# A change to a kernel

A Trainium2 kernel in raw Bass. Each change is traced through the code before it is run; then its result is given, and at the end why.

## The inputs

From the reference program:

~~~python
D_MODEL = 1024
BATCH = 1
SEQ = 256
DEPTH = 2
DEC_BATCH = 8
DEC_SEQ = 1
PAST_LEN = 2048
PAGE_SIZE = 128
N_LAYERS_A = (DEPTH + 1) // 2
N_LAYERS_B = DEPTH // 2
DN_HEADS = 8
DN_DK = 128
DN_DV = 128
DN_QK_W = DN_HEADS * DN_DK
DN_V_W = DN_HEADS * DN_DV
CONV_WIDTH = 4
CONV_CH = 2 * DN_QK_W + DN_V_W
CHUNK = 64
POOL_WINDOWS = (2, 4, 8, 16)
POOL_GROUPS = len(POOL_WINDOWS)
POOL_W = D_MODEL
POOL_GW = POOL_W // POOL_GROUPS
POOL_BUF = max(POOL_WINDOWS) - 1
N_MEM = 256
X_HEADS = 4
X_DH = 128
X_W = X_HEADS * X_DH
D_FF = 2816
N_EXPERTS = 8
TOP_K = 2
D_FF_EXPERT = 3584
A_IN_W = CONV_CH + DN_V_W + 2 * DN_HEADS + X_W
A_MIX_W = DN_V_W + X_W
B_IN_W = POOL_W + X_W
B_MIX_W = POOL_W + X_W
EPS = 1e-6
kernel_name = "hybrid_deltanet_pool_memxattn_decode_step"
_drawn_inputs = setup_inputs
def setup_inputs(seed: int = 0) -> dict:
    key = jax.random.key(seed)
    ks = iter(jax.random.split(key, 40))
    def nrm(shape, scale):
        return jax.random.normal(next(ks), shape, jnp.float32) * scale
    def gain(shape):
        return 1.0 + nrm(shape, 0.1)
    na, nb = N_LAYERS_A, N_LAYERS_B
    return {
        'x_prompt': nrm((BATCH, SEQ, D_MODEL), 1.0),
        'x_sample': nrm((DEC_BATCH, DEC_SEQ, D_MODEL), 1.0),
        'state_dn': nrm((na, DEC_BATCH, DN_HEADS, DN_DK, DN_DV), 0.1),
        'state_dn_conv': nrm((na, DEC_BATCH, CONV_WIDTH - 1, CONV_CH), 1.0),
        'state_pool': nrm((nb, DEC_BATCH, POOL_BUF, POOL_W), 1.0),
        'cache_mem_k': nrm((DEPTH, DEC_BATCH, N_MEM, X_HEADS, X_DH), 1.0),
        'cache_mem_v': nrm((DEPTH, DEC_BATCH, N_MEM, X_HEADS, X_DH), 1.0),
        'mem_prompt': nrm((BATCH, N_MEM, D_MODEL), 1.0),
        'a_norm1': gain((na, D_MODEL)),
        'a_w_in': nrm((na, D_MODEL, A_IN_W), D_MODEL ** -0.5),
        'a_conv_w': nrm((na, CONV_WIDTH, CONV_CH), CONV_WIDTH ** -0.5),
        'a_a_log': jnp.log(jax.random.uniform(next(ks), (na, DN_HEADS), jnp.float32, 1.0, 16.0)),
        'a_dt_bias': -4.0 + nrm((na, DN_HEADS), 0.5),
        'a_o_norm': gain((na, DN_DV)),
        'a_w_out': nrm((na, A_MIX_W, D_MODEL), A_MIX_W ** -0.5),
        'a_norm2': gain((na, D_MODEL)),
        'a_ffn_wi': nrm((na, D_MODEL, 2 * D_FF), D_MODEL ** -0.5),
        'a_ffn_wo': nrm((na, D_FF, D_MODEL), D_FF ** -0.5),
        'b_norm1': gain((nb, D_MODEL)),
        'b_w_in': nrm((nb, D_MODEL, B_IN_W), D_MODEL ** -0.5),
        'b_pool_w': nrm((nb, POOL_GROUPS, POOL_GW, POOL_GW), POOL_GW ** -0.5),
        'b_pool_scale': gain((nb, POOL_W)),
        'b_w_out': nrm((nb, B_MIX_W, D_MODEL), B_MIX_W ** -0.5),
        'b_norm2': gain((nb, D_MODEL)),
        'b_router': nrm((nb, D_MODEL, N_EXPERTS), D_MODEL ** -0.5),
        'b_moe_wi': nrm((nb, N_EXPERTS, D_MODEL, 2 * D_FF_EXPERT), D_MODEL ** -0.5),
        'b_moe_wo': nrm((nb, N_EXPERTS, D_FF_EXPERT, D_MODEL), D_FF_EXPERT ** -0.5),
        'm_norm': gain((DEPTH, D_MODEL)),
        'm_w_k': nrm((DEPTH, D_MODEL, X_W), D_MODEL ** -0.5),
        'm_w_v': nrm((DEPTH, D_MODEL, X_W), D_MODEL ** -0.5),
        'final_norm': gain((D_MODEL,)),
    }
def setup_inputs(seed=0):
    import zlib
    import numpy as np
    out = dict(_drawn_inputs(seed))
    spreads = {}
    factors = {}
    for name, (base, spread) in spreads.items():
        noise = np.random.default_rng([zlib.crc32(name.encode()), seed]).standard_normal(out[name].shape)
        drawn = base * np.exp(spread * noise) if base else spread * noise
        out[name] = __import__('jax').numpy.asarray(drawn.astype(out[name].dtype))
    for name, factor in factors.items():
        out[name] = (out[name] * factor).astype(out[name].dtype)
    return out
~~~

## The kernel

This version passes the check below. Parts that the changes do not touch are left out, as marked.

~~~python
from contextlib import ExitStack
import numpy as np
import concourse.bass as bass
from concourse import mybir
F32 = mybir.dt.float32
F32R = mybir.dt.float32r
I32 = mybir.dt.int32
ALU = mybir.AluOpType
ACT = mybir.ActivationFunctionType
AX = mybir.AxisListType.X
P = 128
D = 1024
KD = D // P
SEQ, NS = 256, 8
T = SEQ + NS
H = 8
NCH = SEQ // P
CW = 4
CT = 24
PRE = CW - 1 + SEQ + CW * NS
ACTW = PRE - (CW - 1)
S0 = SEQ + CW - 1
XH = 4
# ... lines 24 to 32 left out
SG, SL = 3, 32
C = SG * SL
# ... lines 35 to 41 left out
ARENA = DRAW * DCH + DSET * 2 * DCH
WREG = 28672
# ... lines 44 to 51 left out
assert RSTART % UCH == 0 and RSTART % XCH == 0
UP_SEM = [0, 1, 2, 3, 4, 5, 6, 14, 7, 8, 9, 10, 11, 12, 13, 15]
LOADS = [3] * RDOWN + [2] * (RUP - RDOWN)
# ... lines 55 to 60 stand in the diff
    SPREADS += [("y", lv, 0)] + [("turn", lv - 1, 1)] * (lv > 1) + [("turn", 0, 0), ("turn", 0, 1)] * (lv == 1)
    SPREADS += [("spread", lv, 0)] * (lv < LV - 1) + [("y", lv, 1)]
    SPREADS += [("turn", lv, 0), ("spread", lv, 1)] * (lv < LV - 1)
ON_ACT = {step: i + 1 for i, step in enumerate(SPREADS)}
ROWS_OUT = [("spread", 0, 0), ("masked", 0, 0), ("spread", 0, 1), ("masked", 0, 1)]
for lv in range(1, LV):
# ... lines 67 to 79 left out
AOUT_BANK = [1, 0, 2, 3, 4, 5, 6, 7]
OUT_BANK = [0, 1] + [6, 7] * 3
OUT_ORDER = [6, 7, 4, 5, 8, 9, 10, 11, 2, 3, 0, 1]
OUT_NEED = [2, 3, 4, 5, 6, 6, 6, 6, 7, 8, 9, 10]
DENSE = [(kind, i) for kind, n, _, _ in KINDS for i in range(n)]
ND = len(DENSE)
AT = {c: n for n, c in enumerate(DENSE)}
WIDTH = {kind: w for kind, _, w, _ in KINDS}
SPLIT = {kind: x for kind, _, _, x in KINDS}
HALVED = [n for n, (kind, _) in enumerate(DENSE) if SPLIT[kind]]
TURN = {n: q for q, n in enumerate(HALVED)}
# ... lines 91 to 100 left out
GON = 64
# ... lines 102 to 104 left out
GN = GDT + H
def build(nc, ins, outs):
    ctx = ExitStack()
    with ctx:
# ... lines 109 to 113 left out
        gains = sb("gains", GN)
# ... lines 115 to 123 left out
        sb("weights", WREG + 32)
        def at(name, off, n, dt):
            return nc.alloc_sbuf_tensor_at(name, [P, n], dt, offset=base + 4 * off)
        ring = at("ring", 0, WREG, F32)
# ... lines 128 to 130 left out
        PP = [ctx.enter_context(nc.psum_tensor(f"PP{i}", [P, 1024], F32)) for i in range(4)]
        def bank(b):
            return PP[b // 2][:, (b % 2) * 512:(b % 2) * 512 + 512]
# ... lines 134 to 143 left out
        def cut(buf, at, n):
            return buf[:, at:at + n]
        arena = ARENA
# ... lines 147 to 153 left out
        meml = [at(f"meml{i}", arena + 4096 * i + 2048, 2048, F32R) for i in range(2)]
        cath = [at("cath0", arena, 12 * T, F32R)]
        catl = [at("catl0", arena + 12 * T, 12 * T, F32R)]
        hidh = at("hidh", arena, FT * T, F32R)
        hidl = at("hidl", arena + FT * T, FT * T, F32R)
        uh = [None, at("uh1", arena + 2 * FT * T, KD * T, F32R)]
        ul = [None, at("ul1", arena + 2 * FT * T + KD * T, KD * T, F32R)]
# ... lines 161 to 167 stand in the diff
        T64b = cut(ring, arena + 5280, 1024)
        T64 = [cut(ring, arena + 5280 + 512 * c, 512).rearrange("p (x j) -> p x j", j=64) for c in range(2)]
        GEN = 1056 + 3168 + 4 * 1024 + 648 + 8100
# ... lines 171 to 174 left out
        gen = gat_("gen", 0, GEN)
# ... lines 176 to 183 left out
        cat = cut(gen, 1056, 12 * T).rearrange("p (m c) -> p m c", m=12)
# ... lines 185 to 187 left out
        SC = 8968
        SCN = GEN - SC
        memT = cut(gen, 1056, KD * NM).rearrange("p (k t) -> p k t", k=KD)
        sq = cut(gen, SC, KD * T)
        rt = cut(gen, SC + 2112, 264)
# ... lines 193 to 213 left out
        Ub = [cut(gen, SC + 1024, 1024), cut(ubuf, 0, 1024)]
        vtok = [cut(gen, SC + 2048, 1024), cut(ring, 2048, 1024)]
        ktail = [cut(gen, SC + 3072, 1024), cut(gen, 0, 1024)]
        wrow = [cut(gen, 4224, 1024), cut(ubuf, 1024, 1024)]
        Sb = cut(gen, SC + 5840, 1024)
# ... lines 219 to 225 stand in the diff
        kq = cut(gen, DS, 128).rearrange("p (n c) -> p n c", c=2)
        v64 = cut(gen, DS + 128, 64)
        kqd = cut(gen, DS + 192, 64)
        t64 = cut(gen, DS + 256, 64)
        u64 = cut(gen, DS + 320, 64)
        qku = cut(gen, DS + 384, 64)
        krow = cut(gen, DS + 448, 128)
        kqrow = cut(gen, DS + 704, 128)
        own16 = cut(gen, DS + 1728, 16)
# ... lines 235 to 241 stand in the diff
        poolbuf = cut(gen, SC + 5240, KD * NS * PW)
        pbuf = [cut(gen, o, 2 * PCOL).rearrange("p (m c) -> p m c", m=2) for o in (SC + 5240, 5280)]
        pd = [cut(gen, o, 2 * T).rearrange("p (m c) -> p m c", m=2) for o in (SC + 7552, 8320)]
        pst = cut(ring, arena, 8 * 135)
# ... lines 246 to 272 left out
        first, far = (cut(gen, 6380 + 24 * i, 24) for i in range(2))
# ... lines 274 to 290 left out
        cG, cnG, cdl, ceG, ctail, ceGl, lnb = (cut(small, 328 + 16 * i, 16) for i in range(7))
# ... lines 292 to 304 left out
        def s(name):
            if name not in names:
                names[name] = sem(name)
            return names[name]
# ... lines 309 to 320 left out
        def dense_high(a, n):
            x, q = arrived(a, n), TURN[n]
            if q >= DSET:
                name, count = read_by(HALVED[q - DSET])
                a.wait_ge(s(name), count)
            a.activation(halves(n)[0], x, ACT.Copy).then_inc(s("d_hi"), 1)
        def dense_low(v, n):
            v.wait_ge(s("d_hi"), TURN[n] + 1)
            high, low = halves(n)
            v.tensor_tensor(low, draw[n % DRAW][:, 0:WIDTH[DENSE[n][0]]], high.bitcast(F32), ALU.subtract)\
                .then_inc(s("d_lo"), 1)
        def up_of(c):
            return cut(ring, (RSTART + c % RUP * UCH) % WREG, UCH)
        def down_of(j):
            return cut(ring, (RSTART + j * XCH) % WREG, XCH)
        def cache_of(x):
            return cut(ring, ARENA + x * 2048, 2048)
        def state_part(k, g):
            r = k // 2
# ... lines 340 to 346 stand in the diff
            return b.rearrange("p (x j) -> p x j", j=32)
        def heads128(b):
            return b.rearrange("p (x j) -> p x j", j=P)
        @block.sync
        def _(sp):
# ... lines 352 to 354 left out
            sp.dma_start(gains[:, :], ins["gains"]).then_inc(s("memory_loaded"), 16)
# ... lines 356 to 464 left out
            sp.wait_ge(s("state_stored0"), 32)
# ... lines 466 to 469 left out
        def _(pool):
# ... lines 471 to 488 left out
            for i in range(NST + 1):
                pool.wait_ge(s("ain_mm"), 9 + i)
                pool.dma_start(step_rows[i].rearrange("p (j n) -> p j n", j=4), zrow[0:C].unsqueeze(1).to_broadcast([C, 4, 256]))\
# ... lines 492 to 499 stand in the diff
                    ins_.then_inc(s("faded_late"), 1)
            pool.wait_ge(s("dl_dt"), H)
            for b in (Ub[0], Ub[1], *Yw):
                pool.memset(b, 0.0).then_inc(s("diag_zero"), 1)
# ... lines 504 to 512 stand in the diff
                    ins_ = pool.tensor_copy(heads128(Ub[c])[quad(b), :, quad(b)], heads32(TU[c][:, 0:HALF])[quad(b)])
                ins_.then_inc(s("dl_ud"), 1)
            def cols64(m0):
                return act[:, m0:m0 + H, S0:S0 + CW * (NS - 1) + 1:CW].rearrange("p x b -> p b x")
            def sample_columns():
# ... lines 518 to 520 left out
                pool.tensor_copy(v64.rearrange("p (b x) -> p b x", x=H), cols64(16)).then_inc(s("sd_in"), 1)
            def sample_blocks():
                pool.wait_ge(s("sd_in"), 1)
                for c in range(2):
                    for g in range(4):
# ... lines 526 to 562 stand in the diff
            pool.memset(diag_b, 0.0).then_inc(s("diag_zero"), 1)
            pool.dma_start(poolbuf, ins["poolbuf"]).then_inc(s("poolbuf_loaded"), 16)
# ... lines 565 to 599 left out
        def _(a):
            own = [0]
            def link(ins_):
                own[0] += 1
                ins_.then_inc(s("act_own"), 1)
                a.wait_ge(s("act_own"), own[0])
# ... lines 606 to 712 left out
            def decays(c):
                a.wait_ge(s("dl_neg"), c + 1)
                for x in range(H):
                    a.activation(DT[c][:, x * P:(x + 1) * P], DT[c][:, x * P:(x + 1) * P], ACT.Exp,
                                 bias=cnG[:, c * H + x:c * H + x + 1]).then_inc(s("dl_dt"), 1)
            def diagonal(lv, c):
                a.wait_ge(s("dl_tu"), 2 * lv + c + 1)
                a.activation(heads128(Ub[c])[quad(2), :, quad(2)], heads32(TU[c][:, 0:HALF])[quad(2)], ACT.Copy).then_inc(s("dl_ev"), 1)
            def y_blocks(lv, c):
# ... lines 722 to 724 left out
                ins_.then_inc(s("dl_ev"), 1)
            def turned(lv, c):
                a.wait_ge(s("dl_tr"), 2 * lv + c + 1)
                a.activation(UC[c], bank(4 - 2 * c)[:, HALF:2 * HALF], ACT.Copy).then_inc(s("dl_ev"), 1)
            for t in range(36):
                if t == 33:
                    a.wait_ge(s("dl_tok"), 1)
                    a.activation(vtok[0], PP[1][:, :], ACT.Copy).then_inc(s("dl_vt"), 1)
                    a.wait_ge(s("coef_dif"), 1)
                    for dst, src in ((ceG, cG), (ctail, cdl), (ceGl, cgt[:, 0:16]), (sgb[:, 0:64], sgt[:, 0:64])):
                        a.activation(dst, src, ACT.Exp).then_inc(s("coef_exp"), 1)
                    decays(0)
                if t == 34:
# ... lines 738 to 747 stand in the diff
                a_evict(t)
                if t % 2:
                    next_high(AT["a_in", t // 2])
# ... lines 751 to 796 left out
            def half(b, g):
                return b[:, g * 512:(g + 1) * 512]
            def faded(k, parts=(0, 1)):
                for i in parts:
                    g = groups(k)[i]
                    for q in range(4):
                        n = 16 * (k // 2) + 4 * q + g
                        ins_ = a.activation(state[:, n * P:(n + 1) * P], state[:, n * P:(n + 1) * P], ACT.Copy, scale=sgb[:, n:n + 1])
                    ins_.then_inc(s("faded"), 1)
            y_blocks(3, 0)
            turned(2, 1)
            a.wait_ge(s("sd_mm"), 1)
            a.activation(kqrow, bank(6)[:, 0:P], ACT.Copy).then_inc(s("sd_row"), 1)
            a.wait_ge(s("sd_rows"), 1)
            a.activation(krow, bank(7)[:, P:2 * P], ACT.Copy).then_inc(s("sd_row"), 1)
# ... lines 812 to 818 stand in the diff
            y_blocks(4, 1)
            def key_quads(c):
                for b in (2, 3):
                    a.activation(heads128(Ub[c])[quad(b), :, quad(b)], heads32(TU[c][:, HALF:2 * HALF])[quad(b)], ACT.Copy)
            def first_half(c):
                a.wait_ge(s("dl_tu"), 2 * (LV - 1) + c + 1)
                for b in range(2):
                    a.activation(T64[c][quad(b), :, quad(b)], heads32(TU[c][:, 0:HALF])[quad(b)], ACT.Copy)
            def pair_rows(c):
                a.wait_ge(s("dl_y"), 2 * (LV - 1) + c + 1)
                a.activation(Y64[c], bank(5 - 2 * c)[:, 0:HALF], ACT.Copy).then_inc(s("dl_ev"), 1)
            def lower_pairs(c):
                a.wait_ge(s("dl_z"), 2 * LV + c + 1)
                a.activation(T64[c][quad(1), :, quad(0)], heads32(bank(4 - 2 * c)[quad(1), 0:HALF]), ACT.Copy, scale=-1.0)\
                    .then_inc(s("dl_ev"), 1)
            def half_rows(c):
                a.wait_ge(s("dl_y"), 2 * LV + c + 1)
                a.activation(Y128[c][64:128], bank(5 - 2 * c)[64:128, :], ACT.Copy).then_inc(s("dl_ev"), 1)
            pair_rows(0)
# ... lines 838 to 892 stand in the diff
            a.wait_ge(s("state_stored1"), 32)
            dense_high(a, AT["a_out", 1])
            def residual_norm(i, last, b):
                for t in range(KD):
                    tiles_ = last(t)
# ... lines 898 to 900 left out
                    a.activation(uh[i - 1][:, t * T:(t + 1) * T], h[:, t, :], ACT.Copy, scale=gains[:, b + t:b + t + 1])\
                        .then_inc(s("m_hi"), 1)
                    a.activation(sq[:, t * T:(t + 1) * T], h[:, t, :], ACT.Square).then_inc(s("norm_sq"), 1)
# ... lines 904 to 1001 left out
        def _(v):
            own = [0]
            def link(ins_):
                own[0] += 1
                ins_.then_inc(s("dve_own"), 1)
                v.wait_ge(s("dve_own"), own[0])
            m_lo = [0]
# ... lines 1009 to 1038 left out
            def memory_out(g):
# ... lines 1040 to 1043 left out
                else:
                    half, x = (i - 4) // 2, i % 2
# ... lines 1046 to 1202 left out
            def heads(b):
                return b.rearrange("p (m c) -> p m c", m=H)
# ... lines 1205 to 1226 left out
                v.tensor_tensor(PT[c], heads(PP[0][:, :]), heads(DT[c]), ALU.mult).then_inc(s("dl_pt"), 1)
# ... lines 1228 to 1237 left out
            def diagonal(lv, c):
                v.wait_ge(s("dl_tu"), 2 * lv + c + 1)
                v.tensor_copy(heads128(Ub[c])[quad(3), :, quad(3)], heads32(TU[c][:, 0:HALF])[quad(3)]).then_inc(s("dl_ym"), 1)
            def masked(c):
                if c:
                    v.wait_ge(s("ain_mm"), 36)
                v.tensor_tensor(steps[c].rearrange("p (l x j) -> p l x j", l=LV - 1, j=32),
                                heads32(bank(4 - 2 * c)[:, 0:HALF]).unsqueeze(1).to_broadcast([P, LV - 1, H, 32]),
                                step32.unsqueeze(2).to_broadcast([P, LV - 1, H, 32]), ALU.mult).then_inc(s("dl_ym"), 1)
# ... lines 1247 to 1261 left out
            def pair_blocks(c):
                v.wait_ge(s("dl_z"), 2 * LV + c + 1)
# ... lines 1264 to 1266 left out
                ins_.then_inc(s("dl_un"), 1)
            def half_blocks(c):
                v.wait_ge(s("dl_z"), 2 * LV + 2 + c + 1)
                v.tensor_scalar(heads128(Ub[c])[0:64, :, 64:128], bank(4 - 2 * c)[0:64, :].rearrange("p (x j) -> p x j", j=64),
                                -1.0, None, ALU.mult).then_inc(s("dl_un"), 1)
# ... lines 1272 to 1281 stand in the diff
                rk = bank(7)[:, 2 * P:3 * P].rearrange("p (g i c) -> p i g c", g=4, c=2)
                egs, bs = sgb[:, 0:64], sgb[:, 64:128]
                v.wait_ge(s("sd_rows"), 1)
                link(v.tensor_tensor(by_group(t64), rk[:, :, :, 0], by_group(egs), ALU.mult))
                link(v.tensor_tensor(u64, v64, t64, ALU.subtract))
# ... lines 1287 to 1291 left out
                v.tensor_tensor(cat[:, 0:H, SEQ:T].rearrange("p x b -> p b x"), as_bx(t64), as_bx(qku), ALU.add)\
                    .then_inc(s("sd_cat"), 1)
            v.wait_ge(s("conv_state"), 2)
            decay_mask(0)
            v.wait_ge(s("dl_tok"), 2)
            v.tensor_copy(vtok[1], PP[1][:, :]).then_inc(s("dl_vt"), 1)
# ... lines 1298 to 1328 left out
            diagonal(3, 1)
            y_blocks(4, 0)
            new_blocks(4, 0)
            y_blocks(4, 1)
# ... lines 1333 to 1351 stand in the diff
            def cat_low(k0, k1, cols):
                m_lo[0] += 1
                v.wait_ge(s("m_hi"), m_lo[0])
                lo, hi = (b.rearrange("p (k t) -> p k t", t=T) for b in (catl[0], cath[0]))
                v.tensor_tensor(lo[:, k0:k1, cols], cat[:, k0:k1, cols], hi[:, k0:k1, cols].bitcast(F32), ALU.subtract)\
                    .then_inc(s("m_lo"), 1)
# ... lines 1358 to 1389 stand in the diff
                for t in range(KD):
                    for n in range(chunks * t, chunks * (t + 1) - 1):
                        next_low(AT[CHUNKS[name], n])
                    v.wait_ge(s(f"{name}_mm"), chunks * (t + 1))
                    v.tensor_tensor(h[:, t, :], h[:, t, :], bank(banks[t])[:, 0:T], ALU.add).then_inc(s("h_new"), 1)
# ... lines 1395 to 1398 left out
            def scaled(i, t, g):
                m_lo[0] += 1
                v.wait_ge(s("m_hi"), m_lo[0])
                v.scalar_tensor_tensor(out=ul[i - 1][:, t * T:(t + 1) * T], in0=h[:, t, :], scalar=gains[:, g + t:g + t + 1],
                                       in1=uh[i - 1][:, t * T:(t + 1) * T].bitcast(F32), op0=ALU.mult, op1=ALU.subtract)\
                    .then_inc(s("m_lo"), 1)
# ... lines 1405 to 1413 left out
            def hidden_low(f):
                v.wait_ge(s("hid_hi"), f + 1)
                sl = slice(f * T, (f + 1) * T)
                v.tensor_tensor(hidl[:, sl], hidf[f % 2], hidh[:, sl].bitcast(F32), ALU.subtract).then_inc(s("hid_lo"), 1)
# ... lines 1418 to 1454 left out
            def pooled(n):
# ... lines 1456 to 1460 left out
                for j in range(g + 1):
                    sh, lo, dst = 1 << j, (2 << j) - 1, pbuf[j % 2]
# ... lines 1463 to 1645 left out
            def rows_out(st):
# ... lines 1647 to 1649 left out
                for h in range(2):
                    v.tensor_copy(yslot[0:2 * SL, 512 * h:512 * (h + 1)], z1[64 * h:64 * (h + 1), :])
                    v.wait_ge(s("y_part"), st * 2 + (h + 1))
                    half = yslot[2 * SL:C, 512 * h:512 * (h + 1)]
# ... lines 1654 to 1710 left out
        def _(t_):
# ... lines 1712 to 1719 left out
            def weights(n, nk):
                pe.wait_ge(s("d_lo"), TURN[n] + 1)
                return [x.rearrange("p (k c) -> p k c", k=nk) for x in halves(n)]
            def tile(out, w, col, moving, n, ks, first=True, last=True, ready=None):
                for i, (kw, km) in enumerate(ks):
                    if ready is not None:
                        pe.wait_ge(s("m_lo"), ready(i))
                    mm = split_product(out, [x[:, kw, col:col + P] for x in w],
                                       [x[:, km * n:(km + 1) * n] for x in moving],
                                       first and i == 0, last and i == len(ks) - 1)
                return mm
# ... lines 1731 to 1735 left out
            for g in range(16):
# ... lines 1737 to 1757 left out
                if i < 4:
                    mm = tile(bank(i)[:, 0:NM], w, (i % 2) * P, (memh[l], meml[l]), NM, square,
                              ready=first_ready if g == 0 else None)
# ... lines 1761 to 1906 left out
            def cols(c):
                return slice(c * P, (c + 1) * P)
            def head(x):
                return slice(x * P, (x + 1) * P)
# ... lines 1911 to 1919 left out
            def tokens(c, m0, out):
                for x in range(H):
                    mm = pe.transpose(out[:, head(x)], act[:, m0 + x, cols(c)], ident)
                mm.then_inc(s("dl_tok"), 1)
# ... lines 1924 to 1935 left out
                pe.wait_ge(s("dl_mt"), c + 1)
                blocks32(bank(4 - 2 * c)[:, 0:HALF], own, key_block(c)).then_inc(s("dl_z"), 1)
# ... lines 1938 to 1944 stand in the diff
                    pe.wait_ge(s("dl_ym"), ON_DVE["masked", 0, c])
                for x in range(H):
                    at_ = (lv - 1) * HALF + 32 * x
                    mm = pe.matmul(bank(5 - 2 * c)[quad(x % 4), x // 4 * P:x // 4 * P + P], steps[c][:, at_:at_ + 32], Ub[c][:, head(x)],
                                   start=True, stop=True)
                mm.then_inc(s("dl_y"), 1)
            def step_z(lv, c):
                pe.wait_ge(s("dl_ym"), ON_DVE["y", lv, c])
                pe.wait_ge(s("dl_ev"), max(ON_ACT["y", lv, c], ON_ACT["turn", lv - 1, c]))
# ... lines 1954 to 1965 left out
            def pair_y(c):
                pe.wait_ge(s("dl_tu"), 2 * (LV - 1) + c + 1)
                for x in range(H):
                    for b in (0, 2):
                        mm = pe.matmul(bank(5 - 2 * c)[quad(b + 1), quad(x)], MTb[c][quad(b), x * P + 32 * (b + 1):x * P + 32 * (b + 2)],
# ... lines 1971 to 1977 stand in the diff
                for x in range(H):
                    for b in (0, 2):
                        mm = pe.matmul(bank(4 - 2 * c)[quad(b), HALF + 32 * x:HALF + 32 * x + 32], Y64[c][quad(b + 1), quad(x)],
# ... lines 1981 to 1993 stand in the diff
                                   Ub[c][64:128, x * P + 64:(x + 1) * P], start=True, stop=True)
                mm.then_inc(s("dl_z"), 1)
            def outer(k):
                pe.wait_ge(s("sd_in"), k // 2 + 3)
                if k == 0:
                    pe.wait_ge(s("sd_cat"), 1)
                for i, g in enumerate(groups(k)):
                    if k:
                        pe.wait_ge(s("state_new"), 2 * k - 1 + i)
                    pe.matmul(bank(6 + i), krow[quad(g), :], ublk[k // 2][quad(g), :], start=True, stop=True).then_inc(s("sd_outer"), 1)
            pe.wait_ge(s("conv_silu"), 24)
            pe.wait_ge(s("l2_done"), 2 * H)
# ... lines 2006 to 2009 left out
            pe.wait_ge(s("dl_vt"), 1)
# ... lines 2011 to 2015 left out
            pe.wait_ge(s("dl_vt"), 2)
            gram(1, 8, PP[1])
            pe.wait_ge(s("dl_neg"), 2)
            pe.wait_ge(s("dl_dt"), 2 * H + 1)
# ... lines 2020 to 2039 left out
            pe.wait_ge(s("sd_in"), 2)
# ... lines 2041 to 2046 left out
            sample_sums(DBH // 2, DBH).then_inc(s("sd_mm"), 1)
# ... lines 2048 to 2055 left out
            pe.transpose(bank(7)[:, 2 * P:3 * P], kqrow, ident).then_inc(s("sd_mm"), 1)
# ... lines 2057 to 2060 left out
            step_z(4, 0)
            step_y(4, 1)
            pe.wait_ge(s("sd_u"), 1)
# ... lines 2064 to 2081 stand in the diff
            def head_sums(c, out, at_, n):
                pe.wait_ge(s("on_sq"), c + 1)
                for x in range(H):
                    j, r = x % 4, x // 4
                    mm = pe.matmul(out[32 * j:32 * j + 32, 0:n], pick[:, 31 - r:63 - r], sq[:, x * T + at_:x * T + at_ + n],
# ... lines 2087 to 2163 stand in the diff
                    .then_inc(s("norm_ss"), 1)
            base_f = base_a + 4
            for f in range(FT):
                w = [x.rearrange("p k (g c) -> p k g c", g=2) for x in weights(AT["wi", f], KD)]
# ... lines 2168 to 2171 left out
                for g in range(2):
                    if f == 0:
                        pe.wait_ge(s("h_new"), KD - 1 + g)
                    mm = tile(bank(2 * (f % 4) + g)[:, 0:T], [x[:, :, g, :] for x in w], 0, (uh[1], ul[1]), T, square,
                              ready=(lambda i: base_f + i + 1) if f == 0 and g == 0 else None)
# ... lines 2177 to 2192 left out
            def b_tile(t):
# ... lines 2194 to 2198 left out
                tile(bank(B_BANK[t])[:, 0:T], w, (t % 2) * P, (uh[2], ul[2]), T, square,
                     ready=(lambda i: base_b + i + 1) if t == 0 else None).then_inc(s("bin_mm"), 1)
# ... lines 2201 to 2265 left out
            for t in range(KD):
# ... lines 2267 to 2269 left out
                tile(bank(OUT_BANK[t])[:, 0:T], w, 0, (cath[1], catl[1]), T, [(k, k) for k in OUT_ORDER],
                     ready=(lambda i: base_o + OUT_NEED[i]) if t == 0 else None).then_inc(s("bout_mm"), 1)
# ... lines 2272 to 2363 left out
            for t in range(3):
                n = SL if t < 2 else NS
                for z, done, count in ((1, "xt_lo", 1), (0, "xt_hi", 2)):
                    if t == 0:
                        pe.wait_ge(s(done), count)
                    for x in range(2):
                        rows_ = slice(64 * x, 64 * x + 64)
# ... lines 2371 to 2375 left out
def kernel(**inputs):
# ... lines 2377 to 2398 left out
    J, I = i[:, None], i[None, :]
# ... lines 2400 to 2409 left out
    gains = np.concatenate([col(f["a_norm1"]), col(f["a_norm2"]), col(f["b_norm1"]), col(f["b_norm2"]),
# ... lines 2411 to 2428 left out
        "a_out": tiles(f["a_w_out"][0], P),
# ... lines 2430 to 2444 left out
    sent = {}
# ... lines 2446 to 2454 left out
    S = o["S"].reshape(P, H, P).transpose(1, 0, 2)[None, None]
# ... lines 2456 to 2463 left out
~~~

## The check

Each version is built for the chip and then run in the instruction-level simulator with its race detector on. The run must end, and the outputs must be finite and agree with the reference within bounds. A version can fail by a data race, a semaphore race, a deadlock, NaN or inf, wrong values, a read of memory that it has not written, or a refusal by the build. The simulator fills memory that was never written with NaN and refuses most reads of bytes that still belong to an earlier tile.

## Change 1, to the kernel above

~~~diff
--- before.py
+++ after.py
@@ -55,6 +55,9 @@
 GATHER_BANK = [4, 6, 7]
 EARLIER = [2, 2, 2, 2, 3, 3, 2] + [0] * 9
 LV = 5
+FADED_EARLY = [0, 1, 4, 6, 7]
+FADED_ACT = [2, 3, 5]
+PAIR_ROWS, LOWER_PAIRS, HALF_ROWS = (1, 3), (2, 5), (4, 6)
 HALF = H * 32
 SPREADS = [("spread", 0, 0), ("spread", 0, 1)]
 for lv in range(1, LV):
@@ -161,7 +164,7 @@
         assert 2 * FT * T + 2 * KD * T <= WREG - ARENA
         DT = [cut(ring, arena, 1024), cut(ring, 3072, 1024)]
         MTb = [cut(ring, arena + 1024, 1024), cut(ring, 0, 1024)]
-        kdec = cut(ring, 1024, 1024)
+        kd = cut(ring, 1024, 1024)
         UC = [cut(ring, arena + 3168 + 256 * c, 256) for c in range(2)]
         Y64 = [cut(ring, arena + 3680 + 256 * c, 256) for c in range(2)]
         Y128 = [cut(ring, arena + 4192 + 512 * c, 512) for c in range(2)]
@@ -219,7 +222,6 @@
         steps = [cut(ring, arena + 4192, 1024), Sb]
         Yw = [T64b, cut(ubuf, 1024, 1024)]
         qd = cut(gen, SC + 6864, 1024)
-        WT = cut(ring, 3072, 1024)
         PT = [DT[0].rearrange("p (x c) -> p x c", x=H), cat[:, 0:H, P:2 * P]]
         assert 6864 + 1024 <= SCN
         DS = SC + 4096
@@ -235,7 +237,7 @@
         kpad, upad = (cut(ring, arena + 6400 + 128 * i, 128) for i in range(2))
         assert 4096 + 1744 <= 5840 and 6400 + 256 <= CT * PRE
         urow = cut(gen, DS + 576, 128)
-        ublk = [cut(gen, DS + 704 + 512 * i, 512) for i in range(2)] + [cut(ring, arena + 2112 + 512 * i, 512) for i in range(2)]
+        ublk = [cut(gen, DS + 704 + 512 * i, 512) for i in range(2)] + [cut(ring, arena + CT * PRE + 2 * H * ACTW + 512 * i, 512) for i in range(2)]
         sil = [cut(gen, SC + 2640 + 264 * i, 264) for i in range(2)]
         hidf = [cut(gen, SC + 264 * i, 264) for i in range(2)]
         pin = cut(gen, SC, KD * PCOL).rearrange("p (m c) -> p m c", m=KD)
@@ -340,7 +342,6 @@
             return state[:, 16 * r * P:16 * (r + 1) * P].rearrange("p (q g c) -> p q g c", q=4, g=4)[:, :, g, :]
         def groups(k):
             return (2 * (k % 2), 2 * (k % 2) + 1)
-        FADES = 5
         def quad(b):
             return slice(32 * b, 32 * b + 32)
         def heads32(b):
@@ -492,8 +493,9 @@
                     .then_inc(s("rows_zeroed"), 16)
             pool.wait_ge(s("conv_state"), 2)
             store(outs["conv"], convio)
-            def faded(k):
-                for g in groups(k):
+            def faded(k, parts=(0, 1)):
+                for i in parts:
+                    g = groups(k)[i]
                     for q in range(4):
                         n = 16 * (k // 2) + 4 * q + g
                         ins_ = pool.tensor_scalar(state[:, n * P:(n + 1) * P], state[:, n * P:(n + 1) * P], sgb[:, n:n + 1], None, ALU.mult)
@@ -504,9 +506,6 @@
             pool.memset(kpad, 0.0)
             pool.memset(upad, 0.0).then_inc(s("diag_zero"), 1)
             pool.wait_ge(s("diag_zero"), 8)
-            pool.wait_ge(s("dl_dt"), 2 * H + 1)
-            pool.wait_ge(s("l2_done"), 2 * H)
-            pool.tensor_tensor(heads128(qd), act[:, 0:H, P:SEQ], heads128(qd), ALU.mult).then_inc(s("dl_ud"), 1)
             def diagonal(lv, c):
                 pool.wait_ge(s("dl_tu"), 2 * lv + c + 1)
                 for b in range(2):
@@ -526,37 +525,59 @@
                         pool.tensor_copy(kq_diag[:, 32 * g + c:32 * g + c + 130 * 15 + 1:130], kq[:, g:DBH:4, c])
                 pool.tensor_copy(kpad.rearrange("p (g c) -> p c g", g=4)[:, 0:16, :], kq[:, :, 0].rearrange("p (i g) -> p i g", g=4))
                 pool.tensor_tensor(kqd, kq[:, :, 0], kq[:, :, 1], ALU.mult).then_inc(s("sd_in"), 1)
-            pool.wait_ge(s("dl_ud"), 1)
             diagonal(0, 0)
             diagonal(0, 1)
-            pool.wait_ge(s("dl_ud"), 3)
+            pool.wait_ge(s("dl_ud"), 2)
             sample_columns()
             pool.wait_ge(s("sd_in"), 1)
             diagonal(1, 0)
-            pool.wait_ge(s("dl_ud"), 4)
+            pool.wait_ge(s("dl_ud"), 3)
             sample_blocks()
             pool.wait_ge(s("sd_in"), 2)
             diagonal(1, 1)
-            for lv in range(2, LV - 1):
-                for c in range(2):
-                    diagonal(lv, c)
+            pool.wait_ge(s("dl_ud"), 4)
+            pool.wait_ge(s("dl_dt"), 2 * H + 1)
+            pool.wait_ge(s("l2_done"), 2 * H)
+            pool.tensor_tensor(heads128(kd), act[:, H:2 * H, P:SEQ], heads128(qd), ALU.mult).then_inc(s("dl_ud"), 1)
+            pool.tensor_tensor(heads128(qd), act[:, 0:H, P:SEQ], heads128(qd), ALU.mult).then_inc(s("dl_ud"), 1)
+            pool.wait_ge(s("dl_ud"), 6)
+            diagonal(2, 0)
+            diagonal(2, 1)
+            diagonal(3, 0)
+            pool.wait_ge(s("dl_ud"), 9)
+            pool.wait_ge(s("sd_mm"), 1)
+            faded(0, (0,))
+            pool.wait_ge(s("faded_late"), 1)
+            diagonal(3, 1)
+            pool.wait_ge(s("dl_ud"), 10)
+            faded(0, (1,))
+            pool.wait_ge(s("faded_late"), 2)
             for c in range(2):
                 pool.wait_ge(s("dl_tu"), 2 * (LV - 1) + c + 1)
                 for b in range(2):
                     ins_ = pool.tensor_copy(heads128(Ub[c])[quad(b), :, quad(b)], heads32(TU[c][:, HALF:2 * HALF])[quad(b)])
                 ins_.then_inc(s("dl_ud"), 1)
-            pool.wait_ge(s("dl_ud"), 11)
+            pool.wait_ge(s("dl_ud"), 12)
             pool.wait_ge(s("sd_row"), 3)
             pool.wait_ge(s("sd_cat"), 1)
             for r in range(4):
                 pool.tensor_tensor(ublk[r].rearrange("p (n c) -> p n c", c=P), urow.unsqueeze(1).to_broadcast([P, 4, P]),
                                    own16[:, 4 * r:4 * r + 4].unsqueeze(2).to_broadcast([P, 4, P]), ALU.mult).then_inc(s("sd_in"), 1)
-            pool.wait_ge(s("sd_in"), 6)
-            for k in range(FADES, 8):
-                faded(k)
-            for i in range(4):
+            def sent(i):
                 pool.wait_ge(s("state_new"), 4 * (i + 1))
                 pool.dma_start(outs["state"][i], state[:, i * DCH:(i + 1) * DCH]).then_inc(s(f"state_stored{i // 2}"), 16)
+            faded(1)
+            faded(4)
+            sent(0)
+            faded(6)
+            sent(1)
+            faded(7)
+            pool.wait_ge(s("m_hi"), 3 * KD + 2)
+            lo, hi = (b.rearrange("p (k t) -> p k t", t=T) for b in (catl[0], cath[0]))
+            pool.tensor_tensor(lo[:, H:H + XH, :], cat[:, H:H + XH, :], hi[:, H:H + XH, :].bitcast(F32), ALU.subtract).then_inc(s("m_lo"), 1)
+            sent(2)
+            dense_low(pool, AT["a_out", 0])
+            sent(3)
             pool.wait_ge(s("S_done"), 2)
             pool.dma_start(outs["S"], Sb).then_inc(s("kv_S_stored"), 16)
             pool.wait_ge(s("kv_S_stored"), 80)
@@ -738,10 +759,6 @@
                     decays(1)
                     a.activation(qd, PP[0][:, :], ACT.Exp).then_inc(s("dl_dt"), 1)
                 if t == 35:
-                    a.wait_ge(s("dl_tok"), 3)
-                    for x in range(H):
-                        ins_ = a.activation(kdec[:, x * P:(x + 1) * P], PP[0][:, x * P:(x + 1) * P], ACT.Copy, scale=ceG[:, H + x:H + x + 1])
-                    ins_.then_inc(s("dl_vt"), 1)
                     a.wait_ge(s("diag_zero"), 8)
                     diagonal(0, 0)
                     diagonal(0, 1)
@@ -812,7 +829,6 @@
             diagonal(3, 0)
             y_blocks(3, 1)
             turned(3, 0)
-            faded(0, (0,))
             diagonal(3, 1)
             y_blocks(4, 0)
             turned(3, 1)
@@ -838,55 +854,47 @@
             first_half(0)
             a.wait_ge(s("sd_rows"), 2)
             a.activation(urow, bank(6)[:, P:2 * P], ACT.Copy).then_inc(s("sd_row"), 1)
+            lower_pairs(0)
             pair_rows(1)
-            lower_pairs(0)
             first_half(1)
-            lower_pairs(1)
-            faded(0, (1,))
             key_quads(0)
             half_rows(0)
+            lower_pairs(1)
             key_quads(1)
             half_rows(1)
-            faded(1)
             def solved(c):
                 for g in range(2):
                     a.wait_ge(s("dl_uu"), 2 * c + g + 1)
                     a.activation(half(wrow[c], g), bank(4 - 2 * c + g), ACT.Copy).then_inc(s("dl_u"), 1)
             cat_h = cath[0].rearrange("p (k t) -> p k t", t=T)
             parts = (slice(0, P), slice(P, T))
+            sqv = sq.rearrange("p (k t) -> p k t", t=T)
             def squares(c):
-                sqv = sq.rearrange("p (k t) -> p k t", t=T)
-                a.activation(sqv[:, :, parts[c]], cat[:, 0:H, parts[c]], ACT.Square).then_inc(s("on_sq"), 1)
+                a.wait_ge(s("dl_o"), c + 1)
+                a.activation(sqv[:, :, c * P:(c + 1) * P], heads128(PP[2 * c][:, :]), ACT.Square).then_inc(s("on_sq"), 1)
             def head_root(c):
                 a.wait_ge(s("on_mm"), 2 * c + 1)
-                a.activation(rt[:, parts[c]], bank(0)[:, 0:parts[c].stop - parts[c].start], ACT.Sqrt,
+                a.activation(rt[:, parts[c]], bank(4 - c)[:, 0:parts[c].stop - parts[c].start], ACT.Sqrt,
                              bias=epsc[:, 0:1], scale=1.0 / P).then_inc(s("head_rt"), 1)
+            faded(2)
             solved(0)
-            faded(2)
-            a.wait_ge(s("dl_tok"), 5)
-            for g in range(2):
-                a.activation(half(WT, g), bank(g), ACT.Copy, scale=-1.0).then_inc(s("dl_u"), 1)
             faded(3)
             a.wait_ge(s("dl_o"), 1)
-            a.activation(cat[:, 0:H, parts[0]], PP[0][:, :].rearrange("p (m c) -> p m c", m=H), ACT.Copy).then_inc(s("dl_cat"), 1)
-            a.wait_ge(s("dl_cat"), 1)
+            a.wait_ge(s("sd_cat"), 1)
+            a.activation(sqv[:, :, SEQ:T], cat[:, 0:H, SEQ:T], ACT.Square).then_inc(s("on_sq"), 1)
             squares(0)
+            faded(5, (0,))
+            head_root(0)
             solved(1)
-            head_root(0)
-            faded(4)
-            a.wait_ge(s("dl_o"), 2)
-            a.activation(cat[:, 0:H, SEQ - P:SEQ], PP[2][:, :].rearrange("p (m c) -> p m c", m=H), ACT.Copy).then_inc(s("dl_cat"), 1)
-            a.wait_ge(s("dl_cat"), NCH)
-            a.wait_ge(s("sd_cat"), 1)
-            squares(1)
+            faded(5, (1,))
             a.wait_ge(s("att_cat"), 2)
-            a.wait_ge(s("sd_outer"), 16)
             a.activation(cat_h[:, H:H + XH, :], cat[:, H:H + XH, :], ACT.Copy).then_inc(s("m_hi"), 1)
+            a.wait_ge(s("state_stored0"), 32)
+            dense_high(a, AT["a_out", 0])
             a.wait_ge(s("on_done"), 1)
             a.activation(cat_h[:, 0:H, parts[0]], cat[:, 0:H, parts[0]], ACT.Copy).then_inc(s("m_hi"), 1)
+            squares(1)
             head_root(1)
-            a.wait_ge(s("state_stored0"), 32)
-            dense_high(a, AT["a_out", 0])
             for i in range(2):
                 a.wait_ge(s("on_done"), 2 + i)
                 a.activation(cat_h[:, 4 * i:4 * i + 4, parts[1]], cat[:, 4 * i:4 * i + 4, parts[1]], ACT.Copy).then_inc(s("m_hi"), 1)
@@ -1272,10 +1280,10 @@
             def state_sum(k):
                 for i, g in enumerate(groups(k)):
                     v.wait_ge(s("sd_outer"), 2 * k + i + 1)
-                    if k < FADES:
-                        v.wait_ge(s("faded"), 2 * k + i + 1)
+                    if k in FADED_ACT:
+                        v.wait_ge(s("faded"), 2 * FADED_ACT.index(k) + i + 1)
                     else:
-                        v.wait_ge(s("faded_late"), 2 * (k - FADES) + i + 1)
+                        v.wait_ge(s("faded_late"), 2 * FADED_EARLY.index(k) + i + 1)
                     v.tensor_tensor(state_part(k, g), state_part(k, g), heads128(bank(6 + i)), ALU.add).then_inc(s("state_new"), 1)
             def sample_rows():
                 v.wait_ge(s("sd_mm"), 2)
@@ -1333,19 +1341,25 @@
             new_blocks(4, 1)
             triangle(0)
             pair_blocks(0)
+            state_sum(0)
             pair_blocks(1)
-            state_sum(0)
             key_rows(0)
             half_blocks(0)
+            state_sum(1)
             triangle(1)
             half_blocks(1)
-            state_sum(1)
             state_sum(2)
             parts = (slice(0, P), slice(P, T))
             def gated(c):
-                v.wait_ge(s("on_sq"), c + 1)
-                link(v.scalar_tensor_tensor(out=cat[:, 0:H, parts[c]], in0=z[:, :, parts[c]], scalar=gains[:, GON:GON + 1],
-                                            in1=cat[:, 0:H, parts[c]], op0=ALU.mult, op1=ALU.mult))
+                v.wait_ge(s("on_sq"), c + 2)
+                cols = slice(c * P, (c + 1) * P)
+                v.scalar_tensor_tensor(out=cat[:, 0:H, cols], in0=z[:, :, cols], scalar=gains[:, GON:GON + 1],
+                                       in1=heads(PP[2 * c][:, :]), op0=ALU.mult, op1=ALU.mult).then_inc(s("dl_cat"), 1)
+            def sample_gated():
+                v.wait_ge(s("on_sq"), 1)
+                cols = slice(SEQ, T)
+                v.scalar_tensor_tensor(out=cat[:, 0:H, cols], in0=z[:, :, cols], scalar=gains[:, GON:GON + 1],
+                                       in1=cat[:, 0:H, cols], op0=ALU.mult, op1=ALU.mult)
             def head_inverse(c):
                 v.wait_ge(s("head_rt"), c + 2)
                 v.reciprocal(rs[:, parts[c]], rt[:, parts[c]]).then_inc(s("head_inv"), 1)
@@ -1358,32 +1372,38 @@
             v.wait_ge(s("dl_ds"), 1)
             v.tensor_copy(Sb, PP[2][:, :]).then_inc(s("S_done"), 1)
             state_sum(3)
+            v.wait_ge(s("dl_tok"), 5)
+            v.tensor_tensor(vtok[1], vtok[1], PP[1][:, :], ALU.subtract).then_inc(s("dl_vt"), 1)
+            state_sum(4)
+            sample_gated()
             gated(0)
-            state_sum(4)
             head_inverse(0)
+            state_sum(5)
             v.wait_ge(s("on_mm"), 2)
+            v.wait_ge(s("dl_cat"), 1)
             v.tensor_tensor(cat[:, 0:H, parts[0]], cat[:, 0:H, parts[0]], heads(PP[0][:, :]), ALU.mult).then_inc(s("on_done"), 1)
-            state_sum(5)
             state_sum(6)
             gated(1)
+            head_inverse(1)
             state_sum(7)
-            cat_low(H, H + XH, slice(0, T))
-            head_inverse(1)
+            m_lo[0] += 1
+            v.wait_ge(s("m_lo"), m_lo[0])
             cat_low(0, H, parts[0])
             v.wait_ge(s("on_mm"), 4)
+            v.wait_ge(s("dl_cat"), 2)
             tail_ = T - P
             for i in range(2):
                 ev = cat[:, 0:H, parts[1]].rearrange("p (r j) t -> p j r t", j=4)[:, 2 * i:2 * i + 2]
-                rows_ = PP[2 + i][:, :].rearrange("p (j f) -> p j f", j=2)[:, :, 0:2 * tail_].rearrange("p j (r t) -> p j r t", r=2)
+                rows_ = PP[1 + i][:, :].rearrange("p (j f) -> p j f", j=2)[:, :, 0:2 * tail_].rearrange("p j (r t) -> p j r t", r=2)
                 ins_ = v.tensor_tensor(ev, ev, rows_, ALU.mult)
             ins_.then_inc(s("on_done"), 2)
-            dense_low(v, AT["a_out", 0])
             for i in range(2):
                 cat_low(4 * i, 4 * i + 4, parts[1])
             v.wait_ge(s("dl_ds"), NCH)
             v.wait_ge(s("dl_o"), NCH)
             link(v.tensor_tensor(heads(Sb), heads(Sb), per_head(1, ceGl), ALU.mult))
-            v.tensor_tensor(Sb, Sb, PP[1][:, :], ALU.add).then_inc(s("S_done"), 1)
+            v.tensor_tensor(Sb, Sb, PP[3][:, :], ALU.add).then_inc(s("S_done"), 1)
+            v.wait_ge(s("d_lo"), TURN[AT["a_out", 0]] + 1)
             dense_low(v, AT["a_out", 1])
             v.wait_ge(s("kv_S_stored"), 80)
             def residual(name, chunks, banks, i, g):
@@ -1938,7 +1958,7 @@
             def spread_in(lv, c):
                 pe.wait_ge(s("dl_ev"), ON_ACT["spread", lv, c])
                 pe.wait_ge(s("dl_ym"), ON_DVE["spread", lv, c])
-                pe.wait_ge(s("dl_ud"), 1 + 2 * lv + c + 1)
+                pe.wait_ge(s("dl_ud"), 2 * lv + c + 1 + 2 * (lv > 1))
             def step_y(lv, c):
                 spread_in(lv - 1, c)
                 if lv == 1:
@@ -1971,7 +1991,7 @@
                                        TU[c][quad(b), quad(x)], start=True, stop=True)
                 mm.then_inc(s("dl_y"), 1)
             def pair_z(c):
-                pe.wait_ge(s("dl_ev"), len(ON_ACT) + c + 1)
+                pe.wait_ge(s("dl_ev"), len(ON_ACT) + PAIR_ROWS[c])
                 upper = block_of(TU[c], HALF)
                 for x in range(H):
                     pe.matmul(bank(4 - 2 * c)[quad(1), quad(x)], upper(x, 1), Y64[c][quad(1), quad(x)], start=True, stop=True)
@@ -1981,13 +2001,13 @@
                                        upper(x, b + 1), start=True, stop=True)
                 mm.then_inc(s("dl_z"), 1)
             def half_y(c):
-                pe.wait_ge(s("dl_ev"), len(ON_ACT) + 2 + c + 1)
+                pe.wait_ge(s("dl_ev"), len(ON_ACT) + LOWER_PAIRS[c])
                 for x in range(H):
                     mm = pe.matmul(bank(5 - 2 * c)[64:128, 64 * x:64 * x + 64], MTb[c][0:64, x * P + 64:(x + 1) * P], T64[c][0:64, x, :],
                                    start=True, stop=True)
                 mm.then_inc(s("dl_y"), 1)
             def half_z(c):
-                pe.wait_ge(s("dl_ev"), len(ON_ACT) + 4 + c + 1)
+                pe.wait_ge(s("dl_ev"), len(ON_ACT) + HALF_ROWS[c])
                 pe.wait_ge(s("dl_un"), c + 1)
                 for x in range(H):
                     mm = pe.matmul(bank(4 - 2 * c)[0:64, 64 * x:64 * x + 64], Y128[c][64:128, 64 * x:64 * x + 64],
@@ -2064,18 +2084,17 @@
             pe.transpose(bank(6)[:, P:2 * P], upad, ident).then_inc(s("sd_rows"), 1)
             pair_y(0)
             step_z(4, 1)
-            pe.wait_ge(s("dl_vt"), 3)
             pe.wait_ge(s("dl_kt"), 1)
             gram(0, 0, PP[0])
+            pair_z(0)
             pair_y(1)
-            pair_z(0)
             outer(0)
+            half_y(0)
             pair_z(1)
-            half_y(0)
             pe.wait_ge(s("dl_pt"), 1)
             tokens(0, 8, PP[0])
+            half_z(0)
             half_y(1)
-            half_z(0)
             outer(1)
             pe.wait_ge(s("dl_kt"), 2)
             gram(1, 0, PP[0])
@@ -2087,77 +2106,74 @@
                                    start=(r == 0), stop=(r == H // 4 - 1))
                 mm.then_inc(s("on_mm"), 1)
             pe.wait_ge(s("dl_un"), 3)
-            pe.wait_ge(s("dl_ud"), 10)
+            pe.wait_ge(s("dl_ud"), 12)
             for x in range(H):
                 mm = pe.matmul(PP[2][:, head(x)], Ub[0][:, head(x)], vtok[0][:, head(x)], start=True, stop=True)
                 if x % 4 == 3:
                     mm.then_inc(s("dl_uu"), 1)
             half_z(1)
             outer(2)
-            pe.wait_ge(s("dl_un"), 4)
-            pe.wait_ge(s("dl_ud"), 11)
-            pe.wait_ge(s("dl_pt"), 2)
-            for x in range(H):
-                mm = pe.matmul(PP[0][:, head(x)], kdec[:, head(x)], Ub[1][:, head(x)], start=True, stop=True)
-            mm.then_inc(s("dl_tok"), 1)
             for x in range(H):
                 pe.wait_ge(s("dl_u"), x // 4 + 1)
                 mm = pe.matmul(PP[2][:, head(x)], ktail[0][:, head(x)], wrow[0][:, head(x)], start=True, stop=True)
             mm.then_inc(s("dl_ds"), 1)
-            pe.wait_ge(s("dl_u"), 4)
+            pe.wait_ge(s("dl_pt"), 2)
             for x in range(H):
                 mm = pe.matmul(PP[0][:, head(x)], wrow[0][:, head(x)], PT[0][:, x, :], start=True, stop=True)
             mm.then_inc(s("dl_o"), 1)
+            outer(3)
             pe.wait_ge(s("S_done"), 1)
+            pe.wait_ge(s("dl_un"), 4)
             for x in range(H):
-                pe.matmul(PP[1][:, head(x)], Ub[1][:, head(x)], vtok[1][:, head(x)], start=True, stop=False)
-                mm = pe.matmul(PP[1][:, head(x)], WT[:, head(x)], Sb[:, head(x)], start=False, stop=True)
+                mm = pe.matmul(PP[1][:, head(x)], kd[:, head(x)], Sb[:, head(x)], start=True, stop=True)
+            mm.then_inc(s("dl_tok"), 1)
+            outer(4)
+            head_sums(0, bank(4), 0, P)
+            pe.wait_ge(s("dl_vt"), 3)
+            for x in range(H):
+                mm = pe.matmul(PP[1][:, head(x)], Ub[1][:, head(x)], vtok[1][:, head(x)], start=True, stop=True)
                 if x % 4 == 3:
                     mm.then_inc(s("dl_uu"), 1)
-            outer(3)
-            head_sums(0, bank(0), 0, P)
-            for x in range(H):
-                pe.wait_ge(s("dl_u"), 4 + x // 4 + 1)
-                pe.matmul(PP[2][:, head(x)], Sb[:, head(x)], qd[:, head(x)], start=True, stop=False)
-                mm = pe.matmul(PP[2][:, head(x)], wrow[1][:, head(x)], PT[1][:, x, :], start=False, stop=True)
-            mm.then_inc(s("dl_o"), 1)
-            outer(4)
+            outer(5)
             pe.wait_ge(s("dl_cat"), 1)
             pe.wait_ge(s("head_inv"), 2)
             for x in range(H):
                 col = 32 * (x % 4) + x // 4
                 mm = pe.matmul(PP[0][:, head(x)], ident[:, col:col + 1].to_broadcast([P, P]), rs[:, 0:P], start=True, stop=True)
             mm.then_inc(s("on_mm"), 1)
-            outer(5)
             for x in range(H):
-                mm = pe.matmul(PP[1][:, head(x)], ktail[1][:, head(x)], wrow[1][:, head(x)], start=True, stop=True)
-            mm.then_inc(s("dl_ds"), 1)
+                pe.wait_ge(s("dl_u"), 2 + x // 4 + 1)
+                pe.matmul(PP[2][:, head(x)], Sb[:, head(x)], qd[:, head(x)], start=True, stop=False)
+                mm = pe.matmul(PP[2][:, head(x)], wrow[1][:, head(x)], PT[1][:, x, :], start=False, stop=True)
+            mm.then_inc(s("dl_o"), 1)
             outer(6)
+            head_sums(1, bank(3), P, T - P)
             outer(7)
+            order = [(k, k) for k in (*range(H, H + XH), *range(H))]
+            base_a = 3 * KD + 1
+            need = [1] * XH + [3] * 4 + [4] * 4
+            def a_out_tile(t, k0, k1, ready=None):
+                return tile(bank(AOUT_BANK[t])[:, 0:T], weights(AT["a_out", t], 12), 0, (cath[0], catl[0]), T, order[k0:k1],
+                            first=k0 == 0, last=k1 == len(order), ready=ready)
             pe.wait_ge(s("on_done"), 1)
-            head_sums(1, bank(0), P, T - P)
+            a_out_tile(0, 0, XH, lambda i: base_a + 1)
             pe.wait_ge(s("head_inv"), 3)
             pe.wait_ge(s("dl_cat"), 2)
-            pe.wait_ge(s("state_new"), 16)
             for x in range(H):
                 at_, r = 32 * (x % 4), x // 4
-                mm = pe.matmul(bank(4 + x % 4)[:, r * (T - P):(r + 1) * (T - P)],
+                mm = pe.matmul(bank(2 + x % 4)[:, r * (T - P):(r + 1) * (T - P)],
                                ident[at_:at_ + 32, at_ + r:at_ + r + 1].to_broadcast([32, P]),
                                rs[at_:at_ + 32, P:T], start=True, stop=True)
             mm.then_inc(s("on_mm"), 1)
-            order = [(k, k) for k in (*range(H, H + XH), *range(H))]
-            base_a = 3 * KD + 1
-            need = [1] * XH + [3] * 4 + [4] * 4
-            for t in range(KD):
-                w = weights(AT["a_out", t], 12)
-                if t == 0:
-                    pe.wait_ge(s("on_done"), 1)
-                if t == 1:
-                    pe.wait_ge(s("head_rt"), 3)
-                if t == 2:
+            pe.wait_ge(s("state_new"), 16)
+            for x in range(H):
+                mm = pe.matmul(PP[3][:, head(x)], ktail[1][:, head(x)], wrow[1][:, head(x)], start=True, stop=True)
+            mm.then_inc(s("dl_ds"), 1)
+            a_out_tile(0, XH, len(order), lambda i: base_a + need[XH + i]).then_inc(s("aout_mm"), 1)
+            for t in range(1, KD):
+                if t == 6:
                     pe.wait_ge(s("S_done"), 2)
-                tile(bank(AOUT_BANK[t])[:, 0:T], w, 0, (cath[0], catl[0]), T, order,
-                     ready=(lambda i: base_a + need[i]) if t == 0 else None).then_inc(s("aout_mm"), 1)
+                a_out_tile(t, 0, len(order)).then_inc(s("aout_mm"), 1)
             def sum_squares(i):
                 pe.wait_ge(s("norm_u"), NU + 1 + (FT + 1) * (i - 2))
                 pe.matmul(bank(SUM_BANK[i])[:, 0:T], ones[:, :], sq[:, (KD - 1) * T:KD * T], start=True, stop=True)\
~~~

### Trace

1. The hunks, in order.
 - Constants: `FADED_EARLY`, `FADED_ACT`, and the `dl_ev` offsets `PAIR_ROWS, LOWER_PAIRS, HALF_ROWS`.
 - `kdec` becomes `kd`, same bytes (ring 1024..2048); `WT` goes; `ublk[2..3]` move in the ring.
 - Pool: partial `faded`, `kd` and `qd` products after `diagonal(1, 1)`, `dl_ud` renumbered, `sent(i)`, one `m_lo` and one `d_lo` producer.
 - ACT: no `kdec`, no `WT`; pair and half steps reordered; squares taken from PSUM, with a new sample square on `on_sq`.
 - DVE: `state_sum` reordered, `vtok[1]` minus PP[1], `gated` reading PSUM, `sample_gated`, rows in PP[1] and PP[2], final state from PP[3].
 - PE: new counts, chunk 1 recast as `kd` times `Sb`, `head_sums` in banks 4 and 3, `a_out` tile 0 split.

2. `dl_ud`. Pool increments are (0,0)=1, (0,1)=2, (1,0)=3, (1,1)=4, `kd`=5, `qd`=6, (2,0)=7, (2,1)=8, (3,0)=9, (3,1)=10, keys 11 and 12. `2 * lv + c + 1 + 2 * (lv > 1)` gives 1,2,3,4,7,8,9,10. They match. PE waits 12 before its product of `Ub[0]` with `vtok[0]`, which also covers `kd` and `qd`.

3. `kd` bytes. Could a dense draw still be read at ring 1024? Pool writes `kd` after `dl_ud` 4, so after `diagonal(1, 1)`, whose `dl_tu` chain passes DVE `masked(1)` with `v.wait_ge(s("ain_mm"), 36)`. All a_in products are then done. The loads that later refill the ring are in left-out lines. `kd` reads `qd` before the in-place product on the same cores' partitions, so no cross-core read arises. Its algebra, T(v - k·e^G·S), equals the old U - W·S.

4. `dl_ev` tail. ACT now issues `pair_rows(0)`=1, `lower_pairs(0)`=2, `pair_rows(1)`=3, `half_rows(0)`=4, `lower_pairs(1)`=5, `half_rows(1)`=6. The constants (1,3), (2,5), (4,6) agree. `key_quads(c)` and `first_half(c)` carry no increment, but each precedes the counted ACT instruction that PE waits for on ACT's FIFO queue. PE's `dl_z` order is `pair_z(0)`=11, `pair_z(1)`=12, `half_z(0)`=13, `half_z(1)`=14; `dl_y` is 9, 10, 11, 12. Both match the waits.

5. State fading. Pool fades k=0,1,4,6,7, two `faded_late` each, and DVE's `FADED_EARLY.index(k)` gives 0..4 in that order. ACT fades 2,3,5 with indices 0,1,2. Does fading overwrite `state` before the sample sums read it? Pool holds `pool.wait_ge(s("sd_mm"), 1)` first. `sgb` was exponentiated before `decays(0)` on ACT, and Pool has waited `dl_dt` 17.

6. A deadlock around `state_stored0`? ACT waits for 32, needing `sent(1)`, thus `state_new` 8, thus `state_sum(3)`, which needs `faded` 4 from ACT's earlier `faded(3)` and `outer(3)`. No cycle. DVE's wait for `m_lo` 26 needs Pool past `sent(1)` and `m_hi` 26, both earlier on ACT; that closes too. Pool's `dense_low` follows `sent(2)` (`state_new` 12, `state_sum(5)`), which precedes the DVE wait.

7. `m_lo` values: 26 from Pool, 27, 28, 29 from DVE; `need` gives 26, 28, 29 above `base_a` = 25. DVE waits for 26 before adding, so increments are ordered.

8. `on_sq`. The new ACT order is the sample square first: `a.activation(sqv[:, :, SEQ:T], ...)` with `on_sq`=1, then `squares(0)` with 2, later `squares(1)` with 3. DVE follows: `sample_gated` waits 1, `gated(c)` waits `c + 2`. Did PE follow? `head_sums` stands outside the hunks and still reads `pe.wait_ge(s("on_sq"), c + 1)`. So `head_sums(0, bank(4), 0, P)` waits for 1, the sample square, and then reads `sq[:, x * T + 0 : x * T + 128]`, bytes that `squares(0)` writes and signals only with 2.

9. Does another wait order them? Before `head_sums(0)` PE has waited `dl_pt` 2, `S_done` 1, `dl_un` 4, and for `outer(4)` `sd_in` 5 and `state_new` 7 and 8. `state_new` 8 is `state_sum(3)`, which needs ACT's `faded(3)`, placed before both squares. `S_done` 1 comes from DVE's copy of PP[2], with no dependence on `squares(0)`. The later waits that would help (`dl_u` 3, `head_inv` 2, `dl_cat` 1) come after this read. Nothing closes it.

10. The second call is as loose. `head_sums(1, bank(3), P, T - P)` waits for 2, met by `squares(0)`, and reads columns 128..263. `squares(1)` writes columns 128..255 after `on_done` 1 and after `state_stored0` 32. PE's preceding `outer(7)` waits `state_new` 13 and 14, meaning `state_sum(6)`, which sits before `gated(1)` on DVE, so it does not imply `squares(1)`. PE itself has produced `dl_o` 2, but that only permits `squares(1)`. ACT's write and PE's read are unordered here too.

11. Remaining places. The broadcast into PP[0] waits `dl_cat` 1, after `gated(0)`, which waited for `squares(0)`; so the two PSUM readers and the writer are ordered there. `head_sums(0)` in bank 4 is read by `head_root(0)`, before `solved(1)` on ACT, and PE's write of PP[2] waits `dl_u` 3. Banks 2..5 for the rows wait `head_inv` 3 and `dl_cat` 2. PP[3] waits `state_new` 16. `a_out` tile 6 waits `S_done` 2. These hold.

12. Weighing. No cycle appears in the printed waits, and the renumbered counters match except one. The unchanged `c + 1` in `head_sums` became one short when the sample square took `on_sq` 1. The reads of `sq` at both calls then have no order against ACT's writes of the same SBUF bytes. The race is in the dependency graph on every schedule, so the race detector should report it before any comparison; wrong or stale sums would be the consequence otherwise. The forecast is a data race on `sq`.

Verdict before the run: it fails with a data race (chance of passing: 4 in 100).

### Result

The version failed with a data race.

~~~text
RaceCondition: Single-core race (core 0)
READ(gen_64) without proper synchronization with prior op WRITE(gen_64) which is Activation instruction #303, but this READ is only synchronized with Activation instructions through #302.
Prior Instruction I-2363 : ACT Activation wait:S[dl_o]>=1 out=[dt.float32@gen_64_set+8968:[[17068, 128], [264, 8], [1, 128]]] in=[dt.float32@PP0_set:[[1024, 128], [1, 1024]], 0, 1, 0] func=ActivationFunctionType.Square  update:S[on_sq]++1
Current Instruction I-6785 :  PE Matmult wait:S[on_sq]>=1 out=[dt.float32@PP2_set:[[1024, 32], [1, 128]]] in=[dt.float32@gen_64_set+8968:[[17068, 128], [1, 128]], dt.float32@pick_set+31:[[63, 128], [1, 32]]] start_tensor_calc=True stop_tensor_calc=False tile_size=(128, 32) tile_position=(0, 0) 
~~~

## Trying a fix

Steps 8 and 9 found it: PE I-6785 passes on on_sq>=1, counting only ACT #302, while #303, I-2363, writes the sq columns it reads. The repair must count each call's own square; the shared wait in head_sums also cures step 10's second call.

~~~diff
--- before.py
+++ after.py
@@ -2100,5 +2100,5 @@
             gram(1, 0, PP[0])
             def head_sums(c, out, at_, n):
-                pe.wait_ge(s("on_sq"), c + 1)
+                pe.wait_ge(s("on_sq"), c + 2)
                 for x in range(H):
                     j, r = x % 4, x // 4
~~~

Waits of 2 and 3 put each call after its square, and the second also after the sample square. No cycle shows: squares(0) needs dl_o 1, issued earlier on PE; squares(1) needs dl_o 2, on_done 1 and state_stored0 32, none of which needs head_sums(1) or outer(7). The risk is a fault hidden until now, chiefly the moved ublk blocks or left-out loads into the ring. A pass is the likelier end. Chance of passing: 77 in 100.

The patched version passed the check.

The patched version passed in the simulator, so the wait that was one short is confirmed as the fault; it was not run on a chip. Waits of 2 and 3 cure it: each call of `head_sums` now follows the squares that fill its columns. No part of the change is given up; only the start of the sums ahead of their squares is lost, and that was the fault. The risk named for `ublk` and the ring loads did not show. The second call's wait was never tested alone.

## Why change 1 failed

Separate engines are ordered only by a semaphore. The Trainium skill's architecture overview says engines run in parallel unless a semaphore stands between them, and calls unsynced access to the same memory a real hazard. Before the change `squares(0)` and `squares(1)` were the only printed producers of the count, so `c + 1` protected each read. A chip could read old bytes and form wrong norms; no such run is shown.

The trace in hindsight. The forecast of a data race was right, and steps 8 and 9 decided it.

Step 6 is false in "Pool past `sent(1)` and `m_hi` 26, both earlier on ACT": `sent(1)` runs on Pool and waits `state_new` 8, which DVE's `state_sum(3)` supplies. Its conclusion of no cycle stands.

Step 10 is false in "PE's preceding `outer(7)`": `outer(7)` follows `head_sums(1, bank(3), P, T - P)`. The one before it is `outer(6)`, which waits `state_new` 11 and 12, from `state_sum(5)`. That still lies before `gated(1)` and does not imply `squares(1)`, so the second race is real by the code. The message does not name it; the patched version waits 3 there.

The `dl_ud`, `dl_ev` and `m_lo` counts recount correctly, and the passing run agrees in the simulator. Step 3 left the ring refills to left-out lines.

To carry over. When a change adds, removes or reorders a producer on a counted semaphore, recount every wait on that name, including waits in functions the diff does not touch, and check which write each count now stands for.
